# A change to a kernel

A Trainium2 kernel in raw Bass. Each change is traced through the code before it is run; then its result is given, and at the end why.

## The inputs

From the reference program:

~~~python
D_MODEL = 1024
BATCH = 1
SEQ = 512
DEPTH = 1
GRID_W = 64
CTX_LEN = 256
ATTN_HEADS = 4
ATTN_QK_DIM = 64
ATTN_V_DIM = 2 * ATTN_QK_DIM
ATTN_WIDTH = ATTN_HEADS * ATTN_V_DIM
QKV_WIDTH = 3 * ATTN_WIDTH
AXIS_DIM = ATTN_QK_DIM // 2
ROPE_THETA = 10000.0
Q_BLOCK = 128
POOL_WIDTH = D_MODEL - ATTN_WIDTH
POOL_WINDOWS = (2, 4, 8, 16)
N_POOL_GROUPS = len(POOL_WINDOWS)
POOL_GROUP = POOL_WIDTH // N_POOL_GROUPS
IN_WIDTH = QKV_WIDTH + POOL_WIDTH
N_EXPERTS = 64
TOP_K = 8
N_GROUPS = 8
TOPK_GROUPS = 4
EXPERT_DIM = 256
SHARED_DIM = 256
ROUTED_SCALE = 2.5
EXPERT_BLOCK = 256
EPS = 1e-6
kernel_name = "hybrid_diffattn_pool_moe_dit_layer"
_drawn_inputs = setup_inputs
def setup_inputs(seed: int = 0) -> dict:
    key = jax.random.key(seed)
    ks = jax.random.split(key, 32)
    f32 = jnp.float32
    L, D, E, F, FS = DEPTH, D_MODEL, N_EXPERTS, EXPERT_DIM, SHARED_DIM
    def nrm(k, shape, scale=1.0):
        return jax.random.normal(k, shape, f32) * scale
    def gain(k, shape, s=0.05):
        return 1.0 + s * jax.random.normal(k, shape, f32)
    return {
        "x": nrm(ks[0], (BATCH, SEQ, D)),
        "c": nrm(ks[1], (BATCH, D)),
        "ctx": nrm(ks[2], (BATCH, CTX_LEN, D)),
        "c_ctx": nrm(ks[3], (D,)),
        "w_ada": nrm(ks[4], (L, D, 6 * D), D ** -0.5),
        "b_ada": nrm(ks[5], (L, 6 * D), 0.01),
        "g_pre_mix": gain(ks[6], (L, D)),
        "g_post_mix": gain(ks[7], (L, D)),
        "g_pre_ffn": gain(ks[8], (L, D)),
        "g_post_ffn": gain(ks[9], (L, D)),
        "w_in": nrm(ks[10], (L, D, IN_WIDTH), D ** -0.5),
        "lambda_q1": nrm(ks[11], (L, ATTN_QK_DIM), 0.1),
        "lambda_k1": nrm(ks[12], (L, ATTN_QK_DIM), 0.1),
        "lambda_q2": nrm(ks[13], (L, ATTN_QK_DIM), 0.1),
        "lambda_k2": nrm(ks[14], (L, ATTN_QK_DIM), 0.1),
        "g_subln": gain(ks[15], (L, ATTN_V_DIM)),
        "w_pool": nrm(ks[16], (L, N_POOL_GROUPS, POOL_GROUP, POOL_GROUP), POOL_GROUP ** -0.5),
        "b_pool": nrm(ks[17], (L, POOL_WIDTH), 0.01),
        "pool_scale": gain(ks[18], (L, POOL_WIDTH), 0.1),
        "w_out": nrm(ks[19], (L, D, D), D ** -0.5),
        "w_router": nrm(ks[20], (L, D, E), D ** -0.5),
        "router_bias": nrm(ks[21], (L, E), 0.01),
        "w_e_gate": nrm(ks[22], (L, E, D, F), D ** -0.5),
        "w_e_up": nrm(ks[23], (L, E, D, F), D ** -0.5),
        "w_e_down": nrm(ks[24], (L, E, F, D), F ** -0.5),
        "w_sh_gate": nrm(ks[25], (L, D, FS), D ** -0.5),
        "w_sh_up": nrm(ks[26], (L, D, FS), D ** -0.5),
        "w_sh_down": nrm(ks[27], (L, FS, D), FS ** -0.5),
    }
def setup_inputs(seed=0):
    import zlib
    import numpy as np
    out = dict(_drawn_inputs(seed))
    spreads = {}
    factors = {}
    for name, (base, spread) in spreads.items():
        noise = np.random.default_rng([zlib.crc32(name.encode()), seed]).standard_normal(out[name].shape)
        drawn = base * np.exp(spread * noise) if base else spread * noise
        out[name] = __import__('jax').numpy.asarray(drawn.astype(out[name].dtype))
    for name, factor in factors.items():
        out[name] = (out[name] * factor).astype(out[name].dtype)
    return out
~~~

## The kernel

This version passes the check below. Parts that the changes do not touch are left out, as marked.

~~~python
from contextlib import ExitStack
import concourse.bass as bass
import numpy as np
from concourse import mybir
F32 = mybir.dt.float32
F32R = mybir.dt.float32r
I32 = mybir.dt.int32
U32 = mybir.dt.uint32
ALU = mybir.AluOpType
ACT = mybir.ActivationFunctionType
AX = mybir.AxisListType.X
P = 128
D = 1024
KD = D // P
T = 512
NT = T // P
CTX = 256
NC_ = CTX // P
KEYS = CTX + T
NKEY = KEYS // P
HEADS = 4
E = 64
# ... lines 23 to 45 left out
C_ID = 0
# ... lines 47 to 89 left out
def build(nc, a, hbuf, sums, out):
    with ExitStack() as ctx:
        def sb(name, shape, dt=F32):
            return ctx.enter_context(nc.sbuf_tensor(name, shape, dt))
        def sem(name):
            return ctx.enter_context(nc.semaphore(name))
        xres = sb("xres", [P, NT, D])
        cst = sb("cst", [P, NCONST])
        rows = sb("rows", [P, 4096])
        vec = sb("vec", [P, 192])
# ... lines 100 to 104 left out
        sidx = sb("sidx", [P, 2], I32)
        slot_w = sb("slot_w", [P, PAIRS + 4])
        xg0 = sb("xg0", [P, D])
        brow = sb("brow", [P, E])
        counts = sb("counts", [P, 5, E])
# ... lines 110 to 118 left out
        with ExitStack() as second:
# ... lines 120 to 123 left out
            xg1 = sb2("xg1", [P, D])
        with ExitStack() as third:
            def sb3(name, shape, dt=F32):
                return third.enter_context(nc.sbuf_tensor(name, shape, dt))
            acc = sb3("acc", [P, 2, NT, D])
            fscr = sb3("fscr", [P, D])
        psum = ctx.enter_context(nc.psum_tensor("psum", [P, 4096], F32))
        pp = [psum[:, 1024 * i:1024 * i + 1024] for i in range(4)]
        lamv = lamtab[:, 0:256].rearrange("p (i n) -> p i n", i=4)
        tab = lamtab[0:1, 0:P + 16].bitcast(I32)
        ident = cst[:, C_ID:C_ID + P]
        ones = cst[:, C_ONE:C_ONE + P]
        w_in = ring[:, 8192:24576].rearrange("p (k n) -> p k n", k=KD)
        wa = [r.rearrange("p (k n) -> p k n", k=2)
# ... lines 138 to 143 left out
        xn = rows[:, :].rearrange("p (b k q) -> p b k q", b=4, k=KD)
        hxT = actT[:, 0:4096].rearrange("p (k t) -> p k t", k=KD)
        hcT = actT[:, 4096:6144].rearrange("p (k t) -> p k t", k=KD)
# ... lines 147 to 155 left out
        e12 = [ring[:, c0:c0 + 2 * KEYS].rearrange("p (s n) -> p s n", s=2) for c0 in (20480, 6144, 7680)]
# ... lines 157 to 166 left out
        arow = rows[:, :].rearrange("p (r n) -> p r n", r=4)
# ... lines 168 to 178 left out
        mx = actT[:, 6104:6108].rearrange("p (b s) -> p b s", b=2)
        gsub8 = actT[:, 6038:6039]
        wk = kept[:, 864:896]
        e8 = kept[:, 896:928]
        posm = kept[:, 512:768].rearrange("p (c e) -> p c e", c=NT)
        p8 = kept[:, 768:800]
        sblk = kept[:, 800:832]
        slo = kept[:, 832:864]
        nslo = kept[:, 928:960]
        pick = [r.rearrange("p (k q) -> p k q", k=TOPK) for r in (xres[:, 0, :], rows[:, 0:1024], xres[:, 3, :], xg0[:])]
        place2 = [r.rearrange("p (k v b) -> p k v b", k=TOPK, v=2) for r in (xres[:, 1, :], rows[:, 1024:2048])]
        weq = heads[:, 3072:5120].rearrange("p (c k e) -> p c k e", c=NT, k=TOPK)
        slot_g = cst[:, C_TRI:C_TRI + 4 * (PAIRS + 4)].bitcast(I32)
        vraw = rows[:, 1024:1024 + 2 * PAIRS]
        xg = [xg0[:], xg1[:]]
        xT = xres[:, 0:2, :].rearrange("p b (k q) -> p b k q", k=KD)
        ysb = xres[:, 2:4, :]
        cur_d = rows[:, 0:2048].rearrange("p (j n) -> p j n", j=FJ)
        ysh = [rope[:, 0:1024], xres[:, 2, :], xres[:, 3, :], rows[:, 0:1024]]
        x1b = wring[:, 5 * EW:5 * EW + NT * D].rearrange("p (t n) -> p t n", t=NT)
        sg_sh = rows[:, 2048:2304]
        hmid_sh = rows[:, 2304:2560]
        hT_sh = rows[:, 2560:3072].rearrange("p (b j q) -> p b j q", b=2, j=FJ)
        sg = rows[:, 2048:2304]
        hmid = rows[:, 2304:2560]
# ... lines 204 to 209 stand in the diff
        ssq = vec[:, 88:94]
        rstd = vec[:, 94:100]
        gsub = vec[:, 100:101]
        bpool = vec[:, 101:105]
        pscale = vec[:, 105:109]
        dots = vec[:, 109:111]
        lam = vec[:, 111:112]
        ossq = vec[:, 120:136]
        orst = vec[:, 136:152]
        yssq = vec[:, 152:156]
        yrst = vec[:, 156:160]
        hssq = vec[:, 160:164]
        hrst = vec[:, 164:168]
        fssq = vec[:, 168:172]
        frst = vec[:, 172:176]
        btab = vec[:, 176:180]
        rsum = vec[:, 180:184]
        srow = vec[:, 184:186]
        s_c = sem("c_loaded")
        s_cst = sem("identity_loaded")
# ... lines 230 to 239 stand in the diff
        s_brow = sem("b_ada_loaded")
        s_part = [sem(f"ada_half_row_added{i}") for i in range(2)]
        s_ad2 = sem("ada_shift_scale")
        s_ad0 = sem("ada_bank_cleared")
        s_ad2d = sem("ada_shift_scale_kept")
        s_dots = sem("lambda_dots")
        s_grow = [sem(f"gain_row_loaded{i}") for i in range(3)]
        s_wout = sem("w_out_loaded")
        s_wpool = sem("w_pool_loaded")
        s_wr = sem("router_loaded")
        s_rb = sem("router_bias_loaded")
        s_wg = [sem(f"gate_up_loaded{i}") for i in range(NB)]
        s_wd = [sem(f"down_loaded{i}") for i in range(NB)]
        s_w = sem("gate_up_arrived")
        s_wdn = sem("down_arrived")
        s_hst = [sem(f"h_stored{i}") for i in range(2)]
        s_out = sem("out_stored")
        s_silc = sem("silu_c")
        s_sq = sem("tile_rms")
        s_xn = sem("tile_normalised")
        s_tp = sem("tile_transposed")
        s_tev = sem("tile_evacuated")
        s_adc = sem("ada_columns")
        s_mod = sem("modulated")
        s_ip = sem("in_projection")
        s_ipe = sem("in_projection_evacuated")
# ... lines 266 to 303 left out
        s_tab = sem("block_table")
        s_gi = sem("gather_indices_set")
        s_si = sem("scatter_indices_set")
# ... lines 307 to 313 left out
        s_gt = [sem(f"gathered{i}") for i in range(2)]
# ... lines 315 to 324 left out
        s_yev = sem("down_evacuated")
        s_scat = sem("scattered")
        s_routed = sem("all_scattered")
        s_zero = sem("zeros_ready")
        s_sum0 = sem("sums_cleared")
        s_yin = [[sem(f"sums{j}_loaded{i}") for j in range(2)] for i in range(NT)]
        s_comb = sem("sums_added")
        s_last = sem("last_tile_stored")
        s_mixed = [sem(f"mixed_rows_stored{i}") for i in range(NT)]
        s_frs = sem("final_rms")
        s_fin = sem("final_ready")
        s_pgo = sem("pool_passed")
        s_ca = sem("act_order")
        s_cd = sem("dve_order")
        block = ctx.enter_context(nc.Block())
        NSMALL = 8
        HALF_ROWS = (4, 6, 7, 9, 11, 12, 14, 16)
        UNITS = NT * HEADS
        OUT_POOL = [(j, n) for j in range(HEADS, KD) for n in range(2)]
        def kp(w, n):
            return w.rearrange("(p k) n -> p k n", k=n)
        @block.sync
        def _(sp):
            wada = kp(a["w_ada"][0], KD)
            sp.dma_start(ctx_in, a["ctx"].rearrange("b (c p) d -> p (b c) d", p=P)).then_inc(s_ctx, 16)
# ... lines 350 to 358 stand in the diff
                for i in range(2):
                    if k == 0:
                        sp.wait_ge(s_ad2, 1)
                    else:
                        sp.wait_ge(s_part[i], k)
                    sp.dma_start(wrow[i], wada[:, k, 2 * D + 2048 * i:2 * D + 2048 * i + 2048])\
                      .then_inc(s_wrow[i], 16)
                if k == 0:
                    sp.wait_ge(s_pz, 1)
                    sp.dma_start(part[0:1, :], a["b_ada"][0:1, 2 * D:6 * D]).then_inc(s_brow, 16)
            for i, name in enumerate(("g_post_mix", "g_pre_ffn", "g_post_ffn")):
                sp.wait_ge(s_part[i // 2], KD)
                sp.dma_start(grow[:, i, :], a[name].to_broadcast([P, D])).then_inc(s_grow[i], 16)
            sp.wait_ge(s_ip, 22)
            sp.dma_start(w_out, a["w_out"][0].rearrange("(j p) n -> p j n", p=P)).then_inc(s_wout, 16)
            sp.dma_start(w_r, kp(a["w_router"][0], KD)).then_inc(s_wr, 16)
            sp.dma_start(brow[:], a["router_bias"].to_broadcast([P, E])).then_inc(s_rb, 16)
            def load_gate_up(n):
                srcs = ((a["w_e_gate"][0, n - 1], a["w_e_up"][0, n - 1]) if n else (a["w_sh_gate"][0], a["w_sh_up"][0]))
                for u, src in enumerate(srcs):
                    o = (n % NB) * EW + u * CW
                    sp.dma_start(wring[:, o:o + CW], src.rearrange("(p k) f -> p (k f)", k=KD)).then_inc(s_wg[n % NB], 16)
            def load_down(n):
                src = a["w_e_down"][0, n - 1] if n else a["w_sh_down"][0]
                o = (n % NB) * EW + 2 * CW
                sp.dma_start(wring[:, o:o + CW], src.rearrange("(p j) n -> p (j n)", j=FJ)).then_inc(s_wd[n % NB], 16)
# ... lines 385 to 408 left out
            arrived(0)
            sp.wait_ge(s_oe, UNITS)
            load(1)
            for t in range(NT):
                if t == NT - 1:
                    sp.wait_ge(s_y, NT)
                    load(2)
                sp.wait_ge(s_x1, t + 1)
                sp.dma_start(out[0, t * P:(t + 1) * P, :], xres[:, t, :]).then_inc(s_mixed[t], 16)
                sp.wait_ge(s_h, t + 1)
                sp.dma_start(hbuf[t * P:(t + 1) * P, :], y1[:, t % 2, :]).then_inc(s_hst[t % 2], 16)
            for i in range(2):
                sp.wait_ge(s_hst[i], 16 * NT // 2)
            sp.wait_ge(s_htp, NT)
            load(3)
            sp.wait_ge(s_lg, NT)
            load(4)
            for n in range(1, 3):
                arrived(n)
            sp.wait_ge(s_wkr, 1)
            load(5)
            arrived(3)
            for n in range(NB, NE):
                gate_up_arrived(n - 2)
                if n > NB:
# ... lines 434 to 440 stand in the diff
                    sp.wait_ge(s_gu, last_gate_up_of(n - NB))
                load_gate_up(n)
                if n == NB + 1:
                    sp.wait_ge(s_dn, NT)
                if n > NB + 1:
                    sp.wait_ge(s_dn, last_down_of(n - 1 - NB))
                if n > NB:
                    load_down(n - 1)
            gate_up_arrived(NE - 2)
            down_arrived(NE - 3)
            sp.wait_ge(s_dn, last_down_of(NE - 1 - NB))
            load_down(NE - 1)
            down_arrived(NE - 2)
            arrived(NE - 1)
            sp.wait_ge(s_dn, last_down_of(NE - NB))
            for t in range(ADDED, NT):
                sp.wait_ge(s_mixed[t], 16)
                sp.dma_start(x1b[:, t, :], out[0, t * P:(t + 1) * P, :]).then_inc(s_x1b, 16)
            sp.wait_ge(s_routed, 1)
            for t in range(NT):
                sp.dma_start(acc[:, 0, t, :], sums[t * P:(t + 1) * P, :]).then_inc(s_yin[t][0], 16)
            for t in range(ADDED, NT):
                sp.wait_ge(s_fin, t + 1)
                sp.dma_start(out[0, t * P:(t + 1) * P, :], acc[:, 0, t, :]).then_inc(s_last, 16)
            sp.wait_ge(s_last, 16 * (NT - ADDED))
            sp.wait_ge(s_out, 16 * ADDED)
        @block.gpsimd
        def _(pool):
# ... lines 469 to 477 left out
            pool.wait_ge(s_mod, 2 * KD)
# ... lines 479 to 485 left out
            pool.wait_ge(s_ip, 22)
            pool.memset(zeros, 0.0).then_inc(s_zero, 1)
            hrows = hbuf.rearrange("t (h n) -> (t h) n", h=4)
            def gather(p, q, set_by):
                pool.wait_ge(s_gi, set_by)
                pool.sem_inc(s_pgo, 1)
                for s in range(4):
                    pool.indirect_dma_start(xg[q][:, 256 * s:256 * s + 256], None, hrows,
                                            bass.IndirectOffsetOnAxis(gidx[:, q, s:s + 1].bitcast(U32), 0),
                                            bounds_check=4 * T - 1, oob_is_err=False).then_inc(s_gt[q], 16)
            def scatter(p, q, rows_of_pair, indices_set):
                pool.wait_ge(s_si, indices_set)
                pool.sem_inc(s_pgo, 1)
                pool.indirect_dma_start(sums, bass.IndirectOffsetOnAxis(sidx[:, q:q + 1].bitcast(U32), 0),
                                        rows_of_pair, None, bounds_check=2 * T - 1, oob_is_err=False,
                                        compute_op=ALU.add).then_inc(s_scat, 16)
            def score_of_selected(t):
                pool.wait_ge(s_e8, t + 1)
                pool.tensor_tensor(weq[:, t], weq[:, t], sct[:, t:t + 1, :].to_broadcast([P, TOPK, E]), ALU.mult)\
                    .then_inc(s_wq, 1)
            for t in range(NT):
                score_of_selected(t)
            pool.wait_ge(s_htp, NT)
            for i in range(2):
                pool.wait_ge(s_hst[i], 16 * NT // 2)
            pool.wait_ge(s_tm, NT)
            gather(0, 0, 1)
            pool.wait_ge(s_sh_st[0], 16)
            gather(1, 1, 1)
# ... lines 515 to 525 stand in the diff
                    pool.wait_ge(s_scat, n_landed)
                    scatter(i + (q - 2), q, ysb[:, q], i + (q + 1))
            turns = pool.snap((pairs + 1) // 2)
            n_landed = pool.snap(turns * 32 + 16)
            pool.wait_ge(s_scat, n_landed)
            n_set = pool.snap(turns * 2 + 1)
            scatter(turns * 2 - 2, 0, ysb[:, 0], n_set)
            n_landed = pool.snap(turns * 32 + 32)
            pool.wait_ge(s_scat, n_landed)
            n_set = pool.snap(turns * 2 + 2)
            scatter(turns * 2 - 1, 1, ysb[:, 1], n_set)
            n_landed = pool.snap(turns * 32 + 48)
            pool.wait_ge(s_scat, n_landed)
            pool.sem_inc(s_routed, 1)
            for t in range(ADDED):
                pool.wait_ge(s_mixed[t], 16)
                pool.wait_ge(s_fin, t + 1)
                pool.dma_start(out[0, t * P:(t + 1) * P, :], acc[:, 0, t, :], accum_op=ALU.add).then_inc(s_out, 16)
            n_gathered = pool.snap(turns * 64 + 64)
            for q in range(2):
                pool.wait_ge(s_gt[q], n_gathered)
        @block.scalar
        def _(act):
            order = [0]
            def then(ins):
                order[0] += 1
                ins.then_inc(s_ca, 1)
                act.wait_ge(s_ca, order[0])
# ... lines 554 to 567 stand in the diff
            act.wait_ge(s_cst, 16)
            act.activation(rstd, ssq, ACT.Sqrt, scale=1.0 / D, bias=cst[:, C_EPS:C_EPS + 1]).then_inc(s_sq, 1)
            def keep_turned(t):
                act.wait_ge(s_tp, t + 1)
                dst = hcT[:, :, t * P:(t + 1) * P] if t < NC_ else hxT[:, :, (t - NC_) * P:(t - NC_ + 1) * P]
                act.copy(dst, pp[t % 2][:, :].rearrange("p (k t) -> p k t", k=KD)).then_inc(s_tev, 1)
            for t in range(NC_ + NT):
                keep_turned(t)
            for n in range(22):
                bank = pp[(n % 4) // 2][:, 512 * (n % 2):512 * (n % 2) + 512]
                act.wait_ge(s_ip, n + 1)
                if n < 4:
                    act.copy(kT[:, n, 0:CTX], bank[:, 0:CTX]).then_inc(s_ipe, 1)
                elif n < 12:
                    if n >= 6:
                        act.wait_ge(s_rope, n - 5)
                    act.copy(raw[:, n % 2, :], bank).then_inc(s_ipe, 1)
                elif n < 16:
                    act.copy(pT[:, n - 12, :], bank).then_inc(s_ipe, 1)
                else:
                    act.copy(vv[:, n - 16, :], bank).then_inc(s_ipe, 1)
                if n in HALF_ROWS:
                    k = HALF_ROWS.index(n)
                    act.wait_ge(s_wrow[1], 16 * (k + 1))
                    act.activation(wrow[1], wrow[1], ACT.Copy, scale=sc2[:, k, 0:1]).then_inc(s_pmul, 1)
            act.wait_ge(s_dots, 1)
            then(act.activation(dots, dots, ACT.Exp))
            act.sem_inc(s_sq, 1)
            def exponentials(u, s):
# ... lines 597 to 600 left out
                c0 = 2 * KEYS * (u % 2) + KEYS * s
                act.activation(e12[u % 3][:, s, :], psum[:, c0:c0 + KEYS], ACT.Exp, bias=nmx[:, u % 2, s:s + 1],
                               scale=SCALE, accum_out=lsum[:, u, s:s + 1]).then_inc(s_exp, 1)
            def keep_probabilities(u):
# ... lines 605 to 607 left out
                act.copy(aT[:, u % 2].rearrange("p (b c) q -> p b (c q)", b=2),
# ... lines 609 to 639 left out
            def y_rms(t):
                act.wait_ge(s_y, t + 1)
                then(act.activation(junk, pp[t % 2], ACT.Square, accum_out=yssq[:, t:t + 1]))
                act.activation(yrst[:, t:t + 1], yssq[:, t:t + 1], ACT.Sqrt, scale=1.0 / D,
                               bias=cst[:, C_EPS:C_EPS + 1]).then_inc(s_yrs, 1)
            def h_rms(t):
                act.wait_ge(s_x1, t + 1)
                then(act.activation(junk, xres[:, t, :], ACT.Square, accum_out=hssq[:, t:t + 1]))
                act.activation(hrst[:, t:t + 1], hssq[:, t:t + 1], ACT.Sqrt, scale=1.0 / D,
                               bias=cst[:, C_EPS:C_EPS + 1]).then_inc(s_hrs, 1)
            def keep_h_turned(t):
                act.wait_ge(s_htp, t + 1)
                act.copy(hTt[t], pp[3].rearrange("p (k t) -> p k t", k=KD)).then_inc(s_hte0, 1)
# ... lines 653 to 655 left out
            def table_of(func):
                then(act.activation(vec[:, 188:189], cst[:, C_EPS:C_EPS + 1], func))
# ... lines 658 to 662 left out
            def shared_keep(n):
                act.wait_ge(s_ht, n + 1)
                if n >= 2:
                    act.wait_ge(s_dn, n - 1)
                act.copy(hT_sh[:, n % 2], pp[1][:, 512:512 + F].rearrange("p (j q) -> p j q", j=FJ)).then_inc(s_hte, 1)
            def shared_rows(n):
                act.wait_ge(s_dn, n + 1)
                if n == 1:
                    act.wait_ge(s_mixed[2], 16)
                if n == 2:
                    act.wait_ge(s_tm, NT)
                act.copy(ysh[n], pp[3 if n == 2 else 0]).then_inc(s_yev, 1)
                act.wait_ge(s_yev, n + 1)
                act.dma_start(sums[n * P:(n + 1) * P, :], ysh[n]).then_inc(s_sh_st[n], 16)
# ... lines 677 to 689 left out
            def copy_down(e, w0):
                act.wait_ge(s_wdn, e + 2)
                for j in range(FJ):
                    act.copy(cur_d[:, j, :], wring[:, bass.ds(w0 + j * D, D)]).then_inc(s_cdn, 1)
            def gather_index(p, q):
                act.wait_ge(s_xte, p - 1)
                act.copy(gidx[:, q, :], slot_g[:, bass.ds((p + 1) * 4, 4)]).then_inc(s_gi, 1)
            def scatter_index(p, q):
                act.copy(sidx[:, q:q + 1], slot_idx[:, bass.ds(p + 1, 1)]).then_inc(s_si, 1)
# ... lines 699 to 712 left out
            keep_h_turned(1)
            table_of(ACT.Exp)
            logit_exponentials(1)
            table_of(ACT.Sqrt)
            keep_h_turned(2)
            y_rms(3)
            h_rms(3)
            table_of(ACT.Exp)
            logit_exponentials(2)
            table_of(ACT.Silu)
            act.wait_ge(s_h, NT)
            shared_silu(0)
            keep_h_turned(3)
            table_of(ACT.Exp)
            logit_exponentials(3)
            table_of(ACT.Silu)
            shared_silu(1)
            shared_keep(0)
            shared_silu(2)
            shared_keep(1)
            place_distances(2)
            shared_rows(0)
            pick_places(2)
            place_distances(3)
            pick_places(3)
# ... lines 738 to 744 stand in the diff
            pairs = act.snap((nb + 1) // 2)
            def keep_y(n, q, scattered):
                act.wait_ge(s_dn, n)
                act.wait_ge(s_scat, scattered)
                act.copy(ysb[:, q], pp[q]).then_inc(s_yev, 1)
            def open_pass(p, q):
                gather_index(p + 2, q)
                w = down_weights(p)
                act.wait_ge(s_gu, p + (NT + 1))
                act.activation(sg, pp[2][:, 512 * q:512 * q + F], ACT.Silu).then_inc(s_sil, 1)
                return w
            def close_pass(p, q, w):
                keep_y(p + (NT + 1), 1 - q, p * 16 + 16)
# ... lines 758 to 765 stand in the diff
            act.sem_inc(s_yev, 1)
            scatter_index(-1, 1)
            copy_down(*w)
            w = open_pass(1, 1)
            close_pass(1, 1, w)
            with act.Fori(2, pairs, 2) as i:
                for q in range(2):
                    w = open_pass(i + q, q)
                    close_pass(i + q, q, w)
            turns = act.snap((pairs + 1) // 2)
            n_down = act.snap(turns * 2 + (NT + 1))
            n_scattered = act.snap(turns * 32 + 16)
            keep_y(n_down, 1, n_scattered)
            scatter_index(turns * 2 - 1, 1)
            table_of(ACT.Sqrt)
            act.wait_ge(s_routed, 1)
            for t in range(NT):
                act.dma_start(acc[:, 1, t, :], sums[T + t * P:T + (t + 1) * P, :]).then_inc(s_yin[t][1], 16)
            for t in range(NT):
                act.wait_ge(s_comb, t + 1)
                then(act.activation(fscr[:], acc[:, 0, t, :], ACT.Square, accum_out=fssq[:, t:t + 1]))
                act.activation(frst[:, t:t + 1], fssq[:, t:t + 1], ACT.Sqrt, scale=1.0 / D,
                               bias=cst[:, C_EPS:C_EPS + 1]).then_inc(s_frs, 1)
# ... lines 789 to 800 stand in the diff
                return last
            def turn(t):
                pe.wait_ge(s_xn, t + 1)
                if t >= 2:
                    pe.wait_ge(s_tev, t - 1)
                for k in range(KD):
                    turned = pe.transpose(pp[t % 2][:, k * P:(k + 1) * P], xn[:, t % 4, k, :], ident)
# ... lines 808 to 814 stand in the diff
            for k in range(4):
# ... lines 816 to 835 stand in the diff
                        i = n - 16
                        l = hcT[:, k, i * P:(i + 1) * P] if i < NC_ else hxT[:, k, (i - NC_) * P:(i - NC_ + 1) * P]
                        o, r = bank, w_in[:, k, 1024:1536]
                    last = pe.matmul(o, l, r, start=(k == 0), stop=(k == KD - 1))
                last.then_inc(s_ip, 1)
            def pool_products():
                pe.wait_ge(s_wpool, 16)
                for g in range(4):
                    pe.wait_ge(s_pd, g + 1)
                    pe.matmul(pp[2 + g // 2][:, 512 * (g % 2):512 * (g % 2) + 512], wpool[:, g, :], pT[:, g, :],
                              start=True, stop=True).then_inc(s_pm, 1)
            def modulation_rows():
                pe.wait_ge(s_small, 16 * NSMALL)
                pe.wait_ge(s_poolout, 4)
                for cc in range(8):
                    if cc % 4 == 0:
                        pe.wait_ge(s_part[cc // 4], KD)
                    if cc >= 2:
                        pe.wait_ge(s_adre, cc - 1)
                    pe.matmul(pp[3][:, 512 * (cc % 2):512 * (cc % 2) + 512], ones, part[:, 512 * cc:512 * cc + 512],
                              start=True, stop=True).then_inc(s_adr, 1)
            def scores(u):
                if u == 0:
                    pe.wait_ge(s_rope, 8)
                    pe.wait_ge(s_ipe, 22)
# ... lines 861 to 865 left out
                for s, c0, n in ((0, 0, 512), (1, 0, 256), (1, 256, 512), (0, 512, 256)):
                    o0 = 2 * KEYS * (u % 2) + KEYS * s + c0
                    if (s, c0) == (0, 512):
                        pe.wait_ge(s_scs, u + 1)
                    last = pe.matmul(psum[:, o0:o0 + n], qT[64 * s:64 * s + 64, h, t * P:(t + 1) * P],
                                     kT[64 * s:64 * s + 64, h, c0:c0 + n], start=True, stop=True)
                    if (s, c0) == (1, 0):
                        last.then_inc(s_scs, 1)
                last.then_inc(s_sc, 1)
            def turn_probabilities(u):
# ... lines 876 to 880 left out
                for c in (3, 4, 5, 0, 1, 2):
# ... lines 882 to 884 left out
                    last = pe.transpose(pp[3][:, o0:o0 + P], e12[u % 3][:, 0, c * P:(c + 1) * P], ident)
# ... lines 886 to 898 left out
            def turn_heads(t):
# ... lines 900 to 904 left out
                for h in range(HEADS):
                    o0 = 512 * (t % 2) + h * P
                    last = pe.transpose(pp[2][:, o0:o0 + P], oall[:, t, h, :], ident)
# ... lines 908 to 916 left out
            def turn_h(t):
# ... lines 918 to 922 left out
                for k in range(KD):
                    last = pe.transpose(pp[3][:, k * P:(k + 1) * P],
                                        y1[:, t % 2, k:D:KD], ident)
# ... lines 926 to 937 left out
            for k in range(1, UNITS + 2):
# ... lines 939 to 942 left out
                elif k == UNITS - 1:
# ... lines 944 to 982 left out
            def table_rows():
                pe.wait_ge(s_bt, 1)
                pe.matmul(pp[1][0:1, 0:P], btab[:, 0:1], ident, start=True, stop=True).then_inc(s_btr, 1)
# ... lines 986 to 1014 left out
            def shared_hidden(n):
                pe.wait_ge(s_hm, n + 1)
                if n:
                    pe.wait_ge(s_hte, n)
                for j in range(FJ):
                    last = pe.transpose(pp[1][:, 512 + j * P:512 + (j + 1) * P], hmid_sh[:, j:F:FJ], ident)
                last.then_inc(s_ht, 2 if n == NT - 1 else 1)
            def shared_down(n):
                pe.wait_ge(s_hte, n + 1)
                if n == 2:
                    pe.wait_ge(s_raw, 1)
                elif n:
                    pe.wait_ge(s_yev, min(n, 2))
                o = pp[3 if n == 2 else 0]
                pe.wait_ge(s_wdn, 1)
                w = wring[:, 2 * CW:3 * CW].rearrange("p (j n) -> p j n", j=FJ)
                for m in range(2):
                    for j in range(FJ):
                        last = pe.matmul(o[:, 512 * m:512 * m + 512], hT_sh[:, n % 2, j, :],
                                         w[:, j, 512 * m:512 * m + 512], start=(j == 0), stop=(j == FJ - 1))
                last.then_inc(s_dn, 2 if n == NT - 1 else 1)
# ... lines 1036 to 1050 left out
            def down(copied, q, e, w0):
                pe.wait_ge(s_wdn, e + 2)
                for j in range(FJ):
                    pe.wait_ge(s_cdn, copied + j)
                    for m in range(2):
                        for g in range(2):
                            last = pe.matmul(pp[q][SUB * g:SUB * g + SUB, 512 * m:512 * m + 512],
                                             hTb[:, j, SUB * g:SUB * g + SUB],
                                             cur_d[:, j, 512 * m:512 * m + 512] if g else
                                             wring[:, bass.ds(w0 + (2 * CW + j * D + 512 * m), 512)],
                                             start=(j == 0), stop=(j == FJ - 1))
                last.then_inc(s_dn, 1)
            def turn_hidden(q):
                for j in range(FJ):
                    last = pe.transpose(pp[3][:, 512 * q + j * P:512 * q + (j + 1) * P], hmid[:, j:F:FJ], ident)
                last.then_inc(s_ht, 1)
            shared_gate_up(0, range(KD))
            shared_gate_up(1, range(0, 2))
            turn_h(3)
            shared_gate_up(1, range(2, 4))
            logits(3)
            shared_gate_up(1, range(4, KD))
            shared_hidden(0)
            shared_gate_up(2, range(0, 3))
            ranks()
            shared_gate_up(2, range(3, KD))
            shared_hidden(1)
            shared_down(0)
            shared_gate_up(3, range(0, 3))
            slot_table(0)
            shared_gate_up(3, range(3, 4))
            shared_hidden(2)
            slot_table(1)
            slot_table(2)
            table_rows()
            slot_table(3)
            shared_gate_up(3, range(4, 5))
            quarters()
# ... lines 1089 to 1094 stand in the diff
            def open_pass(p, q, w):
                pe.wait_ge(s_xte, p + 1)
                pe.wait_ge(s_w, w[0] + 2)
                gate_up(p, q, w[1])
            def full_pass(p, q, before, w):
                pe.wait_ge(s_hm, p + NT)
                turn_hidden(1 - q)
                open_pass(p, q, w)
                pe.wait_ge(s_hte, p + NT)
                pe.wait_ge(s_yev, p + (NT - 1))
                down(p * 2 + 1, 1 - q, *before)
# ... lines 1106 to 1113 stand in the diff
            with pe.Fori(2, pairs, 2) as i:
                before = weights_of(i - 1)
                w = weights_of(i)
                full_pass(i, 0, before, w)
                w1 = weights_of(i + 1)
                full_pass(i + 1, 1, w, w1)
            turns = pe.snap((pairs + 1) // 2)
            n_down = pe.snap(turns * 2 + NT)
            pe.wait_ge(s_hm, n_down)
            turn_hidden(1)
            pe.wait_ge(s_hte, n_down)
            n_kept = pe.snap(turns * 2 + (NT - 1))
            pe.wait_ge(s_yev, n_kept)
            down(turns * 4 + 1, 1, *weights_of(turns * 2 - 1))
        @block.vector
        def _(dve):
            order = [0]
            def then(ins):
                order[0] += 1
                ins.then_inc(s_cd, 1)
                dve.wait_ge(s_cd, order[0])
            dve.memset(pp[2][:, 0:512], 0.0).then_inc(s_ad0, 1)
            dve.wait_ge(s_sq, 1)
            then(dve.reciprocal(rstd, rstd))
            for t in range(NC_ + NT):
# ... lines 1139 to 1149 stand in the diff
                then(dve.tensor_tensor(modc[:, r].rearrange("p (h k) s -> p h k s", h=2), turned,
                                       bcol[:, r, :].rearrange("p (h k s) -> p h k s", h=2, s=1)
                                       .to_broadcast([P, 2, 4, 2]), ALU.add))
            then(dve.scalar_tensor_tensor(modc[:, 1], modc[:, 1], 1.0,
                                          gcol.rearrange("p (k s) -> p k s", s=1).to_broadcast([P, KD, 2]),
                                          ALU.add, ALU.mult))
            dve.wait_ge(s_tev, NC_ + NT)
            for s, x in ((1, hcT), (0, hxT)):
                for k in range(KD):
                    dve.tensor_scalar(x[:, k, :], x[:, k, :], modc[:, 1, k, s:s + 1], modc[:, 0, k, s:s + 1],
                                      ALU.mult, ALU.add).then_inc(s_mod, 1)
            dve.wait_ge(s_mod, 2 * KD)
            mask = [(i + 16) % 32 for i in range(32)]
            cos, sin = rope[:, 0:T], rope[:, T:2 * T]
            dve.wait_ge(s_rot, 16)
            def add_half_row(k):
                if k == 0:
                    dve.wait_ge(s_brow, 16)
                else:
                    dve.wait_ge(s_part[0], k)
                dve.wait_ge(s_wrow[0], 16 * (k + 1))
                dve.scalar_tensor_tensor(part[:, 0:2048], wrow[0], sc2[:, k, 0:1], part[:, 0:2048],
                                         ALU.mult, ALU.add).then_inc(s_part[0], 1)
            for n in range(4, 12):
                h = (n - 4) % HEADS
                dst = qT[:, h, :] if n < 8 else kT[:, h, CTX:]
                r = raw[:, n % 2, :]
                dve.wait_ge(s_ipe, n + 1)
# ... lines 1178 to 1189 left out
            for g, w in enumerate(WINDOWS):
                p = pT[:, g, :]
                dve.wait_ge(s_ipe, 13 + g)
# ... lines 1193 to 1214 left out
            def keep_modulation_row(cc):
                dve.wait_ge(s_adr, cc + 1)
                dst = rows[:, 512 * cc:512 * cc + 512]
                src = pp[3][:, 512 * (cc % 2):512 * (cc % 2) + 512]
                r, c0 = cc // 2, 512 * (cc % 2)
                if r != 1 and c0 == 0:
                    dve.wait_ge(s_grow[max(r - 1, 0)], 16)
                if r == 1:
                    last = dve.tensor_copy(dst, src)
                elif r == 2:
                    last = dve.scalar_tensor_tensor(dst, src, 1.0, grow[:, 1, c0:c0 + 512], ALU.add, ALU.mult)
                else:
                    last = dve.tensor_tensor(dst, src, grow[:, 0 if r == 0 else 2, c0:c0 + 512], ALU.mult)
# ... lines 1228 to 1272 left out
            def score_maxima(u):
                c0 = 2 * KEYS * (u % 2)
# ... lines 1275 to 1277 left out
                then(dve.tensor_reduce(mx[:, u % 2], psum[:, c0:c0 + 2 * KEYS].rearrange("p (s n) -> p s n", s=2), AX, ALU.max))
# ... lines 1279 to 1290 left out
            def mix_into_x(t):
# ... lines 1292 to 1297 left out
                then(dve.scalar_tensor_tensor(y, pp[t % 2], yrst[:, t:t + 1], arow[:, 0], ALU.mult, ALU.mult))
                dve.sem_inc(s_yk, 1)
                dve.tensor_tensor(xres[:, t, :], xres[:, t, :], y, ALU.add).then_inc(s_x1, 1)
            def expert_input(t):
# ... lines 1302 to 1304 left out
                then(dve.scalar_tensor_tensor(h, xres[:, t, :], hrst[:, t:t + 1], arow[:, 2], ALU.mult, ALU.mult))
                dve.tensor_tensor(h, h, arow[:, 1], ALU.add).then_inc(s_h, 1)
# ... lines 1307 to 1350 left out
            nblk, cum, cnt, own, done = (counts[:, i, :] for i in range(5))
# ... lines 1352 to 1377 left out
            def block_table():
# ... lines 1379 to 1386 left out
                dve.sem_inc(s_tab, 1)
            def onehots(c):
# ... lines 1389 to 1392 left out
                def row(c0, n):
                    return cst[:, c0:c0 + n].rearrange("p (a n) -> p a n", a=1).to_broadcast([P, TOPK, n])
# ... lines 1395 to 1419 left out
            dve.tensor_scalar(slot_g[:, n:n + 12], ident[:, 0:12], 0.0, 4 * FAR, ALU.mult, ALU.add)
# ... lines 1421 to 1432 left out
            def turn_block(q, gathered):
                dve.wait_ge(s_gt[q], gathered)
# ... lines 1435 to 1441 left out
            pairs = dve.snap((nb + 1) // 2)
            with dve.Fori(0, pairs, 2) as i:
# ... lines 1444 to 1461 left out
            def finish(t):
# ... lines 1463 to 1465 left out
                last = dve.scalar_tensor_tensor(y, y, frst[:, t:t + 1], arow[:, 3], ALU.mult, ALU.mult)
# ... lines 1467 to 1476 left out
_INS = ["x", "c", "ctx", "c_ctx", "w_ada", "b_ada", "g_pre_mix", "g_post_mix", "g_pre_ffn", "g_post_ffn", "w_in",
        "lambda_q1", "lambda_k1", "lambda_q2", "lambda_k2", "g_subln", "w_pool", "b_pool", "pool_scale", "w_out",
        "w_router", "router_bias", "w_e_gate", "w_e_up", "w_e_down", "w_sh_gate", "w_sh_up", "w_sh_down"]
def kernel(**inputs):
# ... lines 1481 to 1491 left out
    out = nc.dram_tensor("out_y", (1, T, D), F32, kind="ExternalOutput").ap()
    hbuf = nc.dram_tensor("h_rows", (T, D), F32, kind="Internal").ap()
    sums = nc.dram_tensor("expert_sums", (2 * T, D), F32, kind="Internal").ap()
# ... lines 1495 to 1497 left out
~~~

## The check

Each version is built for the chip and then run in the instruction-level simulator with its race detector on. The run must end, and the outputs must be finite and agree with the reference within bounds. A version can fail by a data race, a semaphore race, a deadlock, NaN or inf, wrong values, a read of memory that it has not written, or a refusal by the build. The simulator fills memory that was never written with NaN and refuses most reads of bytes that still belong to an earlier tile. The race detector takes semaphore waits and drains, with what follows from them, as order. Queue order serves between TensorE's matmuls and transposes, except in the row-tile case below; on another engine it does not order a compute instruction's write after an earlier compute instruction's read, whatever the distance. It also counts as data races, when nothing orders them, two engines on one PSUM bank and 32-partition quadrant, reads included; two matmuls from different row tiles of one tiling mode into one bank and quadrant; and two Pool instructions in which different Q7 cores both read or both write the same 16 partitions, the cores being counted from each operand's start partition. A wait on an engine's compute instruction covers its earlier compute instructions. Most reads of SBUF or PSUM bytes last written under another tensor's name are refused, padding included.

## Change 1, to the kernel above

~~~diff
--- before.py
+++ after.py
@@ -204,6 +204,8 @@
         hTb = rows[:, 2560:2816].rearrange("p (j q) -> p j q", j=FJ)
         sc2 = vec[:, 0:16].rearrange("p (k s) -> p k s", s=2)
         c2 = vec[:, 16:32].rearrange("p (s k) -> p s k", s=2)
+        gbrow = counts[0:3 * KD].rearrange("p a e -> p (a e)")[:, 0:P]
+        gbcol = vec[:, 32:56]
         gcol = vec[:, 32:40]
         bcol = vec[:, 40:56].rearrange("p (r k) -> p r k", r=2)
         modc = vec[:, 56:88].rearrange("p (r k s) -> p r k s", r=2, s=2)
@@ -230,10 +232,12 @@
         s_rot = sem("rotation_loaded")
         s_small = sem("small_loaded")
         s_gb = sem("pre_mix_columns_loaded")
+        s_gbt = sem("pre_mix_columns_turned")
+        s_gbk = sem("pre_mix_columns_kept")
         s_x = sem("x_loaded")
         s_ctx = sem("ctx_loaded")
         s_wa = [sem(f"ada_row_loaded{i}") for i in range(KD)]
-        s_win = [sem(f"w_in_{n}_loaded") for n in ("k", "q", "pool", "v")]
+        s_win = [sem(f"w_in_{n}_loaded") for n in ("k", "q", "pool", "v", "k_later_rows")]
         s_wrow = [sem(f"ada_half_row_loaded{i}") for i in range(2)]
         s_pz = sem("ada_sums_cleared")
         s_pmul = sem("ada_half_row_times_silu")
@@ -350,9 +354,13 @@
             sp.dma_start(xres[:], a["x"].rearrange("b (c p) d -> p (b c) d", p=P)).then_inc(s_x, 16)
             for k in range(KD):
                 sp.dma_start(wa[k // 2][:, k % 2, :], wada[:, k, 0:2 * D]).then_inc(s_wa[k], 16)
-            win = kp(a["w_in"][0], KD)
+            win = a["w_in"][0].rearrange("(k p) n -> p k n", k=KD)
             for i, c0 in enumerate((512, 0, 1536, 1024)):
-                sp.dma_start(w_in[:, :, c0:c0 + 512], win[:, :, c0:c0 + 512]).then_inc(s_win[i], 16)
+                if i:
+                    sp.dma_start(w_in[:, :, c0:c0 + 512], win[:, :, c0:c0 + 512]).then_inc(s_win[i], 16)
+                else:
+                    sp.dma_start(w_in[:, 0:4, c0:c0 + 512], win[:, 0:4, c0:c0 + 512]).then_inc(s_win[0], 16)
+                    sp.dma_start(w_in[:, 4:KD, c0:c0 + 512], win[:, 4:KD, c0:c0 + 512]).then_inc(s_win[4], 16)
             sp.wait_ge(s_tp, NC_ + NT)
             sp.dma_start(wpool, a["w_pool"][0].rearrange("g c e -> c g e")).then_inc(s_wpool, 16)
             for k in range(KD):
@@ -434,7 +442,6 @@
                     down_arrived(n - 3)
                 if n == NB:
                     sp.wait_ge(s_gu, NT)
-                    sp.wait_ge(s_gt[0], 64)
                 else:
                     if n == NB + 1:
                         sp.wait_ge(s_tab, 1)
@@ -515,11 +522,16 @@
             pool.wait_ge(s_sum0, 16)
             pool.wait_ge(s_adre, 8)
             scatter(-3, 0, arow[:, 3], 1)
+            for p in range(2):
+                gather(p + 2, p, p + 2)
+                pool.wait_ge(s_scat, 16 * p + 16)
+                scatter(p - 2, 0, arow[:, 3], 1)
             for t in range(NT):
                 pool.wait_ge(s_sh_st[t], 16)
+            pool.wait_ge(s_tab, 1)
             nb = pool.value_load(ntab[0:1, 0:1], min_val=E, max_val=MAXB - 1)
             pairs = pool.snap((nb + 1) // 2)
-            with pool.Fori(0, pairs, 2) as i:
+            with pool.Fori(2, pairs, 2) as i:
                 for q in range(2):
                     gather(i + (q + 2), q, i + (q + 2))
                     n_landed = pool.snap(i * 16 + (16 * q + 16))
@@ -554,14 +566,16 @@
             act.dma_start(c2[:, 0, :], a["c"][0].rearrange("(p k) -> p k", k=KD)).then_inc(s_c, 16)
             act.dma_start(c2[:, 1, :], a["c_ctx"].rearrange("(p k) -> p k", k=KD)).then_inc(s_c, 16)
             act.dma_start(cst[:, 0:FIRST], a["consts"][:, 0:FIRST]).then_inc(s_cst, 16)
-            act.dma_start(gcol, a["g_pre_mix"][0].rearrange("(p k) -> p k", k=KD)).then_inc(s_gb, 16)
-            act.dma_start(bcol, a["b_ada"][0, 0:2 * D].rearrange("(r p k) -> p r k", r=2, k=KD)).then_inc(s_gb, 16)
+            act.dma_start(gbrow[0:KD, :], a["g_pre_mix"][0].rearrange("(k q) -> k q", k=KD)).then_inc(s_gb, 16)
+            act.dma_start(gbrow[KD:3 * KD, :], a["b_ada"][0, 0:2 * D].rearrange("(k q) -> k q", k=2 * KD)).then_inc(s_gb, 16)
             act.wait_ge(s_c, 32)
             act.activation(sc2.rearrange("p k s -> p s k"), c2, ACT.Silu).then_inc(s_silc, 1)
             for t in range(NC_ + NT):
                 if t == 0:
                     act.wait_ge(s_ctx, 16)
                 if t == NC_:
+                    act.wait_ge(s_gbt, 1)
+                    act.copy(gbcol, pp[3][:, 512:512 + 3 * KD]).then_inc(s_gbk, 1)
                     act.wait_ge(s_x, 16)
                 src = ctx_in[:, t, :] if t < NC_ else xres[:, t - NC_, :]
                 then(act.activation(actT[:, 0:D], src, ACT.Square, accum_out=ssq[:, t:t + 1]))
@@ -738,7 +752,9 @@
             shared_keep(2)
             shared_silu(3)
             shared_rows(1)
+            shared_keep(3)
             shared_rows(2)
+            shared_rows(3)
             act.wait_ge(s_idx, 1)
             act.wait_ge(s_tab, 1)
             nb = act.value_load(ntab[0:1, 0:1], min_val=E, max_val=MAXB - 1)
@@ -758,8 +774,6 @@
                 scatter_index(p - 1, 1 - q)
                 copy_down(*w)
             w = open_pass(0, 0)
-            shared_keep(3)
-            shared_rows(3)
             act.sem_inc(s_cdn, FJ)
             for n in range(1, NT):
                 act.wait_ge(s_sh_st[n], 16)
@@ -789,12 +803,14 @@
         @block.tensor
         def _(pe):
             pe.wait_ge(s_cst, 16)
+            pe.wait_ge(s_gb, 32)
+            pe.transpose(pp[3][:, 512:512 + 3 * KD], gbrow, ident[0:3 * KD, 0:3 * KD]).then_inc(s_gbt, 1)
             pe.wait_ge(s_silc, 1)
             def ada_rows(kk):
                 pe.wait_ge(s_wa[kk], 16)
                 if kk == 0:
                     pe.wait_ge(s_ad0, 1)
-                cols = wa[kk // 2][:, kk % 2, :].rearrange("p (r q h k) -> p r h k q", r=2, h=2, k=4)
+                cols = wa[kk // 2][:, kk % 2, :].rearrange("p (r h k q) -> p r h k q", r=2, h=2, k=4)
                 for n in range(4):
                     last = pe.matmul(pp[2][32 * n:32 * n + 2, 0:512].rearrange("s (k q) -> s k q", k=4), sc2[:, kk, :],
                                      cols[:, n // 2, n % 2], start=(kk == 0), stop=(kk == KD - 1))
@@ -808,7 +824,7 @@
                 turned.then_inc(s_tp, 1)
             for kk in range(KD):
                 last = ada_rows(kk)
-                for t in {3: (0,), 4: (1, 2), 5: (3,), 6: (4, 5)}.get(kk, ()):
+                for t in {2: (0,), 3: (1, 2), 4: (3,), 5: (4,), 6: (5,)}.get(kk, ()):
                     turn(t)
             last.then_inc(s_ad2, 1)
             pe.wait_ge(s_ad2d, 1)
@@ -816,20 +832,26 @@
                 last = pe.transpose(pp[3][:, k * P:(k + 1) * P], ada2[:, k * P:(k + 1) * P], ident)
             last.then_inc(s_adc, 1)
             pe.wait_ge(s_tev, NC_ + NT)
-            for n in range(22):
+            for h in range(2):
+                pe.wait_ge(s_win[4 * h], 16)
+                for n in range(4):
+                    for k in range(4 * h, 4 * h + 4):
+                        if n == 0:
+                            pe.wait_ge(s_mod, k + 1)
+                        last = pe.matmul(pp[n // 2][:, 512 * (n % 2):512 * (n % 2) + CTX],
+                                         w_in[:, k, 512 + n * P:512 + (n + 1) * P], hcT[:, k, :],
+                                         start=(k == 0), stop=(k == KD - 1))
+                    if h:
+                        last.then_inc(s_ip, 1)
+            for n in range(4, 22):
                 bank = pp[(n % 4) // 2][:, 512 * (n % 2):512 * (n % 2) + 512]
-                if n in (0, 4, 12, 16):
+                if n in (4, 12, 16):
                     pe.wait_ge(s_win[(0, 4, 12, 16).index(n)], 16)
-                if n >= 4:
-                    pe.wait_ge(s_ipe, n - 3)
+                pe.wait_ge(s_ipe, n - 3)
                 for k in range(KD):
-                    if n == 0:
-                        pe.wait_ge(s_mod, k + 1)
-                    elif n == 4:
+                    if n == 4:
                         pe.wait_ge(s_mod, KD + k + 1)
-                    if n < 4:
-                        o, l, r = bank[:, 0:CTX], w_in[:, k, 512 + n * P:512 + (n + 1) * P], hcT[:, k, :]
-                    elif n < 16:
+                    if n < 16:
                         c0 = (n - 4) * P if n < 12 else 1536 + (n - 12) * P
                         o, l, r = bank, w_in[:, k, c0:c0 + P], hxT[:, k, :]
                     else:
@@ -1089,6 +1111,8 @@
             shared_gate_up(3, range(5, KD))
             shared_down(1)
             shared_down(2)
+            shared_hidden(3)
+            shared_down(3)
             pe.wait_ge(s_tab, 1)
             nb = pe.value_load(ntab[0:1, 0:1], min_val=E, max_val=MAXB - 1)
             pairs = pe.snap((nb + 1) // 2)
@@ -1106,8 +1130,6 @@
             w0 = weights_of(0)
             pe.wait_ge(s_hm, NT)
             open_pass(0, 0, w0)
-            shared_hidden(3)
-            shared_down(3)
             w1 = weights_of(1)
             pe.wait_ge(s_yev, NT - 1)
             full_pass(1, 1, w0, w1)
@@ -1139,11 +1161,11 @@
                 src = ctx_in[:, t, :] if t < NC_ else xres[:, t - NC_, :]
                 if t >= 4:
                     dve.wait_ge(s_tp, t - 3)
-                dve.tensor_scalar(xn[:, t % 4], src.rearrange("p (q k) -> p k q", k=KD), rstd[:, t:t + 1], None,
+                dve.tensor_scalar(xn[:, t % 4], src.rearrange("p (k q) -> p k q", k=KD), rstd[:, t:t + 1], None,
                                   ALU.mult).then_inc(s_xn, 1)
             dve.wait_ge(s_ad2, 1)
             dve.tensor_copy(ada2, pp[2][:, 0:512]).then_inc(s_ad2d, 1)
-            dve.wait_ge(s_gb, 32)
+            dve.wait_ge(s_gbk, 1)
             dve.wait_ge(s_adc, 1)
             for r in range(2):
                 turned = pp[3][:, 0:512].rearrange("p (k r h j) -> p r h k j", k=4, r=2, h=2)[:, r, :, :, 0:2]
~~~

### Trace

1. The hunks in order.
- Names: `gbrow` is 24 partitions by 128 columns of `counts`. `gbcol` is `vec[:, 32:56]`, covering `gcol` and `bcol`.
- Semaphores: `s_gbt` and `s_gbk` are new, and `s_win` gains a fifth entry.
- SP: `w_in` rows are read as `(k p)`, and the k columns load in two halves.
- SP: `sp.wait_ge(s_gt[0], 64)` before `load_gate_up(NB)` is dropped.
- Pool: the first two loop trips are peeled. Their scatters become `scatter(p - 2, 0, arow[:, 3], 1)`, a wait on `s_tab` is added, and the loop starts at 2.
- ACT: the gain and bias DMAs target `gbrow`, and a copy from `pp[3]` fills `gbcol`.
- ACT: `shared_keep(3)` and `shared_rows(3)` move before the `s_idx` and `s_tab` waits.
- PE: one new transpose, a new column order in `cols`, earlier turns, a split of the first four in-projections, and `shared_hidden(3)` and `shared_down(3)` moved ahead of the first pass.
- DVE: `xn` is taken as `(k q)`, and `s_gbk` replaces `s_gb`.

2. Layout. Is every contraction index changed together? `xn` now puts feature 128k+q on partition q of slab k. `win` puts row 128k+p in the same place. `cols` picks column 1024r+512h+128k+q, so the modulation columns match. Column k of the turned `gbrow` is g_pre_mix[128k+q], and column 8+8r+k is b_ada[1024r+128k+q]. `gcol` and `bcol` slice these at 32:40 and 40:56. The rows of `w_ada` and the `c2` loads keep `(p k)` together. `y1[:, t % 2, k:D:KD]` pairs with later weights and is untouched. The layout is consistent.

3. The new transpose. The input is [24,128] and the identity `ident[0:24, 0:24]`; the output is [128,24] fp32 in `pp[3][:, 512:536]`, bank 7. PE waits for `s_cst` 16 and `s_gb` 32, the sum of two DMAs at 16 each. ACT waits on `s_gbt` before its copy, and DVE waits on `s_gbk` before reading. The `ada2` transposes write `pp[3][:, 0:512]`, bank 6, so the banks differ. Later DVE writes of `counts` follow its `s_gbk` wait, which follows the transpose. ACT reaches this copy at t=2, and PE needs nothing from ACT compute for it. It closes.

4. Split in-projections. Groups n=0..3 stay open across h=0 and h=1. Do they clear each other's bits? They lie in `pp[n // 2][:, 512 * (n % 2):...]`, banks 0 to 3, one group per bank. The Trainium skill (PSUM) says that a first matmul clears only its own bank and quadrants, so the partial sums survive. For h=0, n=0 the `s_mod` waits are 1..4; for h=1 they are 5..8. `s_win[0]` and `s_win[4]` cover slabs 0..3 and 4..7. `s_ip` rises to 4 in order n=0..3. At n=4 PE waits `s_ipe` 1 before reusing bank 0. The remaining `index(n)` values are 1, 2 and 3, matching q, pool and v.

5. Turns. The order remains 0,1,2,3,4,5. `turn(2)` waits `s_tev` 1, and ACT supplies it after `turn(0)`. DVE's tile 4 waits `s_tp` 1. No cycle appears. The regions of `wa` are left out, so whether an earlier turn exposes an alias is not decided here.

6. The dropped `s_gt[0]` wait. `load_gate_up(NB)` writes columns from 0 of `wring`, slot 0, last read by the shared gate and up products. `sp.wait_ge(s_gu, NT)` remains. Gather 0 writes `xg0`, a different tensor. Harmless by the printed lines.

7. Shared tile 3. `shared_keep(3)` needs `s_ht` 4, and `shared_hidden(3)` takes it from 3 to 5. It also needs `s_dn` 2, so `shared_down(1)` has finished with `hT_sh[:, 1]`. `shared_down(3)` writes `pp[0]` after `s_yev` 2, the evacuation of tile 1. `shared_rows(3)` writes `rows[:, 0:1024]`, which `pick[1]` also uses; `shared_rows(2)` just before it on ACT waits `s_tm` NT, which the slot tables appear to raise (its increment is left out). `copy_down` into `cur_d` still follows the loop `act.wait_ge(s_sh_st[n], 16)`. The PE wait `s_hm` NT still precedes `open_pass(0, 0, w0)`, so `sg` is free. `down` of pass 0 waits `s_yev` 4, hence after `shared_rows(3)`. The bank of `quarters` is left out.

8. The peeled Pool trips. Before the change, i=0 gave `scatter(-2, 0, ysb[:, 0], 1)` and `scatter(-1, 1, ysb[:, 1], 2)`, reading `sidx[:, 0]` and `sidx[:, 1]`. Now both p=0 and p=1 read `sidx[:, 0]` with `s_si` at least 1. The `s_scat` completions are 16 for `scatter(-3, ...)`, 32 for p=0 and 48 for p=1. The p=1 scatter is issued after `gather(3, 1, 3)` and after `pool.wait_ge(s_scat, 32)`.

9. Who next writes `sidx[:, 0]`? ACT runs `scatter_index(-1, 1)`, writing column 1. Then `close_pass(1, 1, w)` runs `keep_y(1 + 5, 0, 32)` followed by `scatter_index(0, 0)`. The latter is `act.copy(sidx[:, 0:1], ...)`. Its waits are `s_dn` 6 and `s_scat` 32. The value 32 covers only the scatters of -3 and p=0. In the old code that was enough, because the scatter ending at 48 read column 1, rewritten only after `close_pass(2, ...)` waits 48. Now the scatter ending at 48 reads column 0.

10. Does another path order that scatter before the ACT copy? Its only completion signal is `s_scat`, and 48 is first awaited by ACT in `close_pass(2, ...)`. `pool.sem_inc(s_pgo, 1)` stands before the DMA, so it cannot show that the offsets were read. `s_dn` 6 comes from the down product of pass 0, fed by gather 0, not by a dummy scatter. The next Pool gather needs `s_gi` 4, which ACT raises in `open_pass(2, ...)`, after the copy. `s_gt` from gather 3 belongs to a DMA issued before the scatter. In the other direction, the scatter waits only `s_si` 1 while the copy takes `s_si` to 3, so the scatter is not held behind the copy either. Both sides can start at `s_scat` 32. Should the copy win, real indices would add `arow[:, 3]` into `sums`; if the scatter is early in time, the accesses still have no semaphore path between them.

11. Remaining Pool points. The real `scatter(0, 0, ysb[:, 0], 3)` keeps its indices, and its wait at i=2 is 48. `s_scat` counts and the final `turns * 32 + 48` agree with the old totals. `arow[:, 3]` was written before `s_adre` 8. The new `s_tab` wait precedes `value_load`, and ACT reaches `gather_index(3, 1)` without needing Pool past p=0. No deadlock shows.

12. Weighing. The layout change, the bank split and the moved shared tile close on printed lines. The index column `sidx[:, 0]` is read by the third dummy scatter and overwritten by ACT after a wait that covers only the second. This lack of order holds on every schedule, and a race detector working on semaphore order should report it before any wrong value matters. The forecast is a data race on `sidx`.

Verdict before the run: it fails with a data race (chance of passing: 6 in 100).

### Result

The version failed with a data race.

~~~text
RaceCondition: Single-core race (core 0)
WRITE(sidx) without proper synchronization with prior op READ(sidx) that updates scattered to 48, but this WRITE only waited on scattered >= 32.
Prior Instruction I-2029 :  PL DMACopy out=[dt.float32@expert_sums_set:[[1024, 1024], [1, 1024]]] in=[dt.float32@rows_set+3072:[[4096, 128], [1, 1024]], dt.uint32@sidx_set:[[2, 128], [1, 1]], R[Pool_val_1023_2027]] queue=qPoolDynamic mode=Copy oob_is_err=False cce_op=AluOpType.add single_packet=False ant_dge_precooked=False  update:S[scattered]+=16
Current Instruction I-2658 : ACT TensorCopy out=[dt.int32@sidx_set:[[2, 128], [1, 1]]] in=[dt.int32@slot_idx_set+1:[[68, 128], [1, 1]]]  update:S[scatter_indices_set]++1
~~~

## Trying a fix

Steps 8 to 10 found it: the READ is the p=1 dummy scatter, complete at `s_scat` 48; the WRITE is `scatter_index(0, 0)`, behind 32. Returning p=1 to column 1, with `s_si` 2, matches the existing waits; ACT's schedule stays unchanged.

~~~diff
--- before.py
+++ after.py
@@ -526,5 +526,5 @@
                 gather(p + 2, p, p + 2)
                 pool.wait_ge(s_scat, 16 * p + 16)
-                scatter(p - 2, 0, arow[:, 3], 1)
+                scatter(p - 2, p, arow[:, 3], p + 1)
             for t in range(NT):
                 pool.wait_ge(s_sh_st[t], 16)
~~~

Column 0 is then read last by the scatter ending at 32, and column 1 by the one ending at 48, which ACT awaits before `scatter_index(1, 1)`. `s_si` 2 cannot block: ACT runs `scatter_index(-1, 1)` before it raises `s_gi` to 3, which Pool awaits first. All counts stay. The remaining risk is a later fault in the main passes or a wrong value that the race hid; the printed lines show none. Chance of passing: 88 in 100.

The patched version passed the check.

The run confirms that the race on `sidx` is gone and that no later fault shows in the simulator; the patched version was not run on a chip. The patch cures the fault and gives up no part of the change. Its wait for `s_si` 2 adds no order that was not there, because `gather(3, 1, 3)` just before it already waits for a later ACT instruction. The other hunks passed only together, so none is proven alone.

## Why change 1 failed

The deciding rule comes from the check: a write that is ordered after an earlier read by a wait on the read's own semaphore needs a count that includes the read's completion; a smaller count serves only where the order follows otherwise, as from other waits or a drain, and here nothing gives it. Before the change, trips q=0 and q=1 alternated columns, and each column was rewritten only after the wait that covered its own last scatter.

A chip is exposed too: the Trainium skill's architecture page calls unsynchronised concurrent access to the same memory a real hazard. Should the copy win, `arow[:, 3]` would be added at real rows of `sums` (not run).

The trace in hindsight. The forecast before the run was right. Step 9 decided it, by carrying the wait of 32 in `keep_y(1 + 5, 0, 32)` to the write of `sidx[:, 0]`; step 10 then searched `s_dn`, `s_gi`, `s_gt` and `s_si` for another order and rightly found none. Steps 3, 5, 7 and 11 leaned on left-out lines, for the later writes of `counts`, the aliases of `wa`, the raiser of `s_tm`, the bank of `quarters` and the `s_adre` increments. Step 12 overstates this where it says that the moved shared tile closes on printed lines, since step 7 left the raiser of `s_tm` and the bank of `quarters` open. The patched version keeps every other part of the change, so the simulator accepts the earlier turns, the moved shared tile and the dropped `s_gt[0]` wait together.

To carry over. When trips of a double-buffered loop are peeled, write out for each trip which index column it reads and which completion count the next writer of that column awaits; a fixed column in place of the alternating one can leave the last read one completion uncovered.
